# A change to a kernel

A Trainium2 kernel in raw Bass. Each change is traced through the code before it is run; then its result is given, and at the end why.

## The inputs

From the reference program:

~~~python
D_MODEL = 1024
BATCH = 1
SEQ = 1024
DEPTH = 1
DEC_BATCH = 8
DEC_SEQ = 4
PAST_LEN = 8192
PAGE_SIZE = 128
POOL_WIDTH = D_MODEL // 2
POOL_WINDOWS = (2, 4, 8, 16)
N_POOL_GROUPS = len(POOL_WINDOWS)
POOL_GROUP = POOL_WIDTH // N_POOL_GROUPS
POOL_PAD = max(POOL_WINDOWS) - 1
N_HEADS = 8
N_KV_HEADS = 2
HEAD_DIM = 64
GQA_GROUP = N_HEADS // N_KV_HEADS
ATTN_WIDTH = N_HEADS * HEAD_DIM
WINDOW = 128
ATTN_BLOCK = 128
D_FF = 4 * D_MODEL
RMS_EPS = 1e-6
NEG_INF = -1e30
IN_SIZES = (POOL_WIDTH, ATTN_WIDTH, N_KV_HEADS * HEAD_DIM, N_KV_HEADS * HEAD_DIM, D_MODEL, D_MODEL)
IN_SPLITS = tuple(int(s) for s in np.cumsum(IN_SIZES)[:-1])
IN_WIDTH = int(sum(IN_SIZES))
kernel_name = "hybrid_pool_swa_gated_decoder_step"
_drawn_inputs = setup_inputs
def setup_inputs(seed: int = 0) -> dict:
    key = jax.random.key(seed)
    ks = jax.random.split(key, 24)
    f32 = jnp.float32
    nrm = lambda k, shape, s: jax.random.normal(k, shape, f32) * s
    return {
        "x_prompt": nrm(ks[0], (BATCH, SEQ, D_MODEL), 1.0),
        "x_sample": nrm(ks[1], (DEC_BATCH, DEC_SEQ, D_MODEL), 1.0),
        "cache_k": nrm(ks[2], (DEPTH, DEC_BATCH, WINDOW, N_KV_HEADS, HEAD_DIM), 1.0),
        "cache_v": nrm(ks[3], (DEPTH, DEC_BATCH, WINDOW, N_KV_HEADS, HEAD_DIM), 1.0),
        "state_pool": nrm(ks[4], (DEPTH, DEC_BATCH, POOL_PAD, POOL_WIDTH), 1.0),
        "c_prompt": nrm(ks[5], (BATCH, D_MODEL), 1.0),
        "c_sample": nrm(ks[6], (DEC_BATCH, D_MODEL), 1.0),
        "w_ada": nrm(ks[7], (DEPTH, D_MODEL, 6 * D_MODEL), 0.5 * D_MODEL ** -0.5),
        "b_ada": nrm(ks[8], (DEPTH, 6 * D_MODEL), 0.01),
        "norm1_g": 1.0 + nrm(ks[9], (DEPTH, D_MODEL), 0.05),
        "w_in": nrm(ks[10], (DEPTH, D_MODEL, IN_WIDTH), D_MODEL ** -0.5),
        "w_pool": nrm(ks[11], (DEPTH, N_POOL_GROUPS, POOL_GROUP, POOL_GROUP), POOL_GROUP ** -0.5),
        "pool_scale": 1.0 + nrm(ks[12], (DEPTH, POOL_WIDTH), 0.1),
        "attn_sinks": nrm(ks[13], (DEPTH, N_HEADS), 1.0),
        "w_a": nrm(ks[14], (DEPTH, POOL_WIDTH, D_MODEL), POOL_WIDTH ** -0.5),
        "w_b": nrm(ks[15], (DEPTH, ATTN_WIDTH, D_MODEL), ATTN_WIDTH ** -0.5),
        "w_out": nrm(ks[16], (DEPTH, D_MODEL, D_MODEL), D_MODEL ** -0.5),
        "norm2_g": 1.0 + nrm(ks[17], (DEPTH, D_MODEL), 0.05),
        "w_up": nrm(ks[18], (DEPTH, D_MODEL, D_FF), D_MODEL ** -0.5),
        "w_down": nrm(ks[19], (DEPTH, D_FF, D_MODEL), D_FF ** -0.5),
        "final_g": 1.0 + nrm(ks[20], (D_MODEL,), 0.05),
    }
def setup_inputs(seed=0):
    import zlib
    import numpy as np
    out = dict(_drawn_inputs(seed))
    spreads = {}
    factors = {'b_ada': 3.522, 'pool_scale': 3.581, 'attn_sinks': 8.0, 'norm2_g': 2.732}
    for name, (base, spread) in spreads.items():
        noise = np.random.default_rng([zlib.crc32(name.encode()), seed]).standard_normal(out[name].shape)
        drawn = base * np.exp(spread * noise) if base else spread * noise
        out[name] = __import__('jax').numpy.asarray(drawn.astype(out[name].dtype))
    for name, factor in factors.items():
        out[name] = (out[name] * factor).astype(out[name].dtype)
    return out
~~~

## The kernel

This version passes the check below. Parts that the changes do not touch are left out, as marked.

~~~python
import concourse.bass as bass
from concourse import mybir
from contextlib import ExitStack
F32 = mybir.dt.float32
F32R = mybir.dt.float32r
ALU = mybir.AluOpType
ACT = mybir.ActivationFunctionType
AX = mybir.AxisListType
P = 128
D = 1024
DK = D // P
TP = 1024
NB, NT = 8, 4
TS = NB * NT
T = TP + TS
TW = (384, 384, 288)
TC = (0, 384, 768)
TM = max(TW)
BLK = TP // P
# ... lines 20 to 24 left out
NG = 4
# ... lines 26 to 32 left out
Q0, U0, KZ, VZ = 0, 4, 8, 9
Z_ROW = (KZ, VZ, 0, 1, 2, 3, 4, 5, 6, 7)
N_Z, N_G, N_AB, N_O, N_F = 10, 16, 8, 8, 64
W_Z = 0
W_P = W_Z + N_Z
W_G = W_P + 1
W_AB = W_G + N_G
W_O = W_AB + N_AB
W_F = W_O + N_O
N_W = W_F + N_F
def unit_dmas(u):
    if 2 <= u < 6:
        return 2
    return 3 if W_AB <= u < W_O else 1
# ... lines 47 to 52 left out
def wait(eng, sem, value):
    if value > 0:
        eng.wait_ge(sem, value)
class Chain:
    def __init__(self, eng, sem):
        self.eng, self.sem, self.k = eng, sem, 0
    def step(self, ins):
        self.k += 1
        ins.then_inc(self.sem, 1)
        self.eng.wait_ge(self.sem, self.k)
# ... lines 63 to 70 left out
def hybrid_decoder_step(nc, a, outs):
    y_p, y_s, nk_p, nv_p, npool_p, nk_s, nv_s, npool_s = outs
    ctx = ExitStack()
    with ctx:
        def sem(name):
            return ctx.enter_context(nc.semaphore(name))
# ... lines 77 to 85 left out
        ROW = 4 * T
        RA, RB, RC, RD = 0, 8 * ROW, 16 * ROW, 32 * ROW
# ... lines 88 to 108 left out
        pool_s = small("pool_s", [P, NG, NB, PAD + NT])
        inv_cnt = small("inv_cnt", [P, NG, 16])
# ... lines 111 to 125 left out
        pool_last = small("pool_last", [P, NG, PAD])
# ... lines 127 to 137 left out
        pool_tail = at("pool_tail", m_pool + 6144, [P, NG, NB * PAD])
# ... lines 139 to 142 left out
        o_hi = at("o_hi", RA, [P, 4, T], F32R)
        o_lo = at("o_lo", RA + 4 * ROW, [P, 4, T], F32R)
        a_hi = at("a_hi", RB, [P, 4, T], F32R)
# ... lines 146 to 148 left out
        x_in = [at(f"x_in{b}", RB + 4096 * b, [P, D]) for b in range(BLK)] + [at("x_in8", RE + 8192, [P, D])]
        xT = at("xT", RC, [P, DK, T])
        z = at("z", RC, [P, 10, T])
        mg_hi = at("mg_hi", RC, [P, DK, T], F32R)
# ... lines 153 to 170 left out
        vs_lo = at("vs_lo", RE, [P, NB, P], F32R)
        vs_hi = at("vs_hi", RE + 8192, [P, NB, P], F32R)
        kv_out = at("kv_out", RE + 20480, [P, 512])
        qs_hi = at("qs_hi", RE + 22528, [P, 4, TS], F32R)
        qs_lo = at("qs_lo", RE + 23040, [P, 4, TS], F32R)
        vn_hi = at("vn_hi", RE + 23552, [P, P], F32R)
        vn_lo = at("vn_lo", RE + 24064, [P, P], F32R)
        pr = at("pr", RE, [P, 2, G, 2 * P])
        pT = at("pT", RE + 8192, [P, NKV, 2, G * P])
        d_hi = at("d_hi", RE + 16384, [P, T], F32R)
        d_lo = at("d_lo", RE + 20608, [P, T], F32R)
        ada_p = [at(f"ada_p{s}", RD + 17408 * s, [P, DK, 4 * P]) for s in range(2)]
        ks_hi = at("ks_hi", RD, [P, SK], F32R)
        ks_lo = at("ks_lo", RD + 4224, [P, SK], F32R)
        ps = at("ps", RD + 8448, [P, 2, SK])
        pst_hi = at("pst_hi", RD + 17408, [P, 9, P], F32R)
        pst_lo = at("pst_lo", RD + 22016, [P, 9, P], F32R)
        q_hi = at("q_hi", RD, [P, 4, P], F32R)
        q_lo = at("q_lo", RD + 2048, [P, 4, P], F32R)
        k_hi = at("k_hi", RD + 4096, [P, TP], F32R)
        k_lo = at("k_lo", RD + 8192, [P, TP], F32R)
        g_out = at("g_out", RD + 12288, [P, 2, T])
        bias_p = at("bias_p", RD + 20736, [P, NH, 2 * P])
        wp_hi = at("wp_hi", RD + 28928, [P, NG, P], F32R)
        wp_lo = at("wp_lo", RD + 30976, [P, NG, P], F32R)
        g_in = at("g_in", RD, [P, 2, 2, T])
        mt = at("mt", RD + 4 * ROW, [P, 2, 3, TM])
        x_res = at("x_res", RD + 16384, [P, 4, TM])
        sq_t = at("sq_t", RD + 25600, [P, 2, TM])
        nrm2 = at("nrm2", RD + 28672, [P, 2, TM])
        diag2 = at("diag2", RD + 31744, [P, 3, P])
        ff_lo = at("ff_lo", RD, [P, DK, T], F32R)
        wo_at = [None, None] + [RB + 8192 * j for j in range(4)] + [RD, RD + 8192]
        wo_hi = [o and at(f"wo_hi{j}", o, [P, DK, P], F32R) for j, o in enumerate(wo_at)]
        wo_lo = [o and at(f"wo_lo{j}", o + 4096, [P, DK, P], F32R) for j, o in enumerate(wo_at)]
        fin_g = at("fin_g", RW + 12288, [P, D])
        y_sq = at("y_sq", RW + 20480, [P, D])
        y_out = [at("y_out0", m_pool, [P, D]), at("y_out1", m_pool + 4096, [P, D]), at("y_out2", RC, [P, D])]
        psum = ctx.enter_context(nc.psum_tensor("psum", [P, 8, 512], F32))
        gates_d = nc.dram_tensor("gates_scratch", [8, P, 2, T], F32, kind="Internal").ap()
        xT_d = nc.dram_tensor("xT_scratch", [P, DK, T], F32, kind="Internal").ap()
        ready = [sem(f"ready{b}") for b in range(8)]
        free = [sem(f"free{b}") for b in range(8)]
        w_in = [sem("w_in0"), sem("w_in1")]
        w_hi_done, w_lo_done = sem("w_hi_done"), sem("w_lo_done")
        c_in, v_in, s_in, tab_in = sem("c_in"), sem("v_in"), sem("s_in"), sem("tab_in")
        const_done, c_sig, c_silu, pad_done = sem("const_done"), sem("c_sig"), sem("c_silu"), sem("pad_done")
        x_land = [sem(f"x_land{b}") for b in range(9)]
        x_sq, xt_saved = sem("x_sq"), sem("xt_saved")
        ms_done, rms_done, diag_done = sem("ms_done"), sem("rms_done"), sem("diag_done")
        ada_in = [sem(f"ada_in{s}") for s in range(2)]
        ada_rest = [sem(f"ada_rest{s}") for s in range(2)]
        gain_done = sem("gain_done")
        n_tmp, n_hi, h_done, hs_done = sem("n_tmp"), sem("n_hi"), sem("h_done"), sem("hs_done")
        kvc_in, bs_in, bp_in, sent, sent_kv = sem("kvc_in"), sem("bs_in"), sem("bp_in"), sem("sent"), sem("sent_kv")
        pool_done, tail_done = sem("pool_done"), sem("tail_done")
        kv_copied, ks_hi_done, ks_done, qs_done, vs_done = sem("kv_copied"), sem("ks_hi_done"), sem("ks_done"), sem("qs_done"), sem("vs_done")
        ss_nmax, ss_exp, ss_p, pst_hi_done = sem("ss_nmax"), sem("ss_exp"), sem("ss_p"), sem("pst_hi_done")
        qk_hi_done, qk_lo_done = sem("qk_hi_done"), sem("qk_lo_done")
        nmax_done, exp_done, p_done = sem("nmax_done"), sem("exp_done"), sem("p_done")
# ... lines 231 to 238 stand in the diff
        ff_sq, ff_hi_done, ff_lo_done = sem("ff_sq"), sem("ff_hi_done"), sem("ff_lo_done")
        yss_done, yms_done, yr_done, y_done, fg_in = (
            sem("yss_done"), sem("yms_done"), sem("yr_done"), sem("y_done"), sem("fg_in"))
        y_sent = [sem("y_sent0"), sem("y_sent1"), sem("y_sent2")]
        act_c, dve_c, pool_c = sem("act_chain"), sem("dve_chain"), sem("pool_chain")
        banks = Banks()
        take, turn = banks.take, banks.of
        last_of = {}
        def cols(t):
            return slice(TC[t], TC[t] + TW[t])
        def weights(u):
            if u == 0:
                return w0_hi, w0_lo
            if u == W_P:
                return wp_hi, wp_lo
            if W_O + 2 <= u < W_F:
                return wo_hi[u - W_O], wo_lo[u - W_O]
            if u > W_F + 56:
                return wd_hi[u - W_F - 56], wd_lo[u - W_F - 56]
            slot = u % 2 if u < W_P else (u - 1) % 2
            return w_hi[slot], w_lo[slot]
        def held_before(u):
            if u < 3 or u == W_P or W_O + 2 <= u < W_F or u > W_F + 56:
                return None
            return {W_G: 8, W_G + 1: 9, W_F: W_O, W_F + 1: W_O + 1}.get(u, u - 2)
        def blocks_of(t):
            return range(3 * t, 3 * t + 3)
        block = ctx.enter_context(nc.Block())
        @block.tensor
        def _(pe):
            mm = nc.tensor.matmul
            def mm3(out, whi, wlo, rhi, rlo, first, last):
                mm(out, whi, rhi, start=first, stop=False)
                mm(out, whi, rlo, start=False, stop=False)
                return mm(out, wlo, rhi, start=False, stop=last)
            def tile(name, bank, t, u, xhi, xlo, ks=range(DK)):
                whi, wlo = weights(u)
                wait(pe, free[bank], take(bank, name))
                for k in ks:
                    last = mm3(psum[:, bank, 0:TW[t]], whi[:, k, :], wlo[:, k, :], xhi[:, k - ks[0], cols(t)], xlo[:, k - ks[0], cols(t)], k == ks[0], k == ks[-1])
                last.then_inc(ready[bank], 1)
                last_of[u] = name
            def turn_vectors():
                pe.wait_ge(c_silu, 1)
                take(3, "cv")
                for j in range(DK):
                    nc.tensor.transpose(psum[:, 3, 16 * j:16 * j + NC], c_sil[0:NC, j * P:(j + 1) * P], ident[0:NC, 0:NC])
                pe.wait_ge(v_in, 64)
                nc.tensor.transpose(psum[:, 3, P:P + 68], v_row[0:68, :], ident[0:68, 0:68]).then_inc(ready[3], 1)
                pe.wait_ge(s_in, 16)
                take(2, "state")
                for g in range(NG):
                    last = nc.tensor.transpose(psum[:, 2, 120 * g:120 * g + 120], s_row[0:120, g * P:(g + 1) * P], ident[0:120, 0:120])
                last.then_inc(ready[2], 1)
            pe.wait_ge(const_done, 4)
            def spread(g):
                wait(pe, free[g], take(g, ("R", g)))
                pe.wait_ge(diag_done, g + 1)
                n = 3 if g < 2 else 2
                last = mm(psum[:, g, 0:n * P], ones[:, :], diag1[:, 3 * g:3 * g + n, :], start=True, stop=True)
                if g == 2:
                    last = mm(psum[:, g, n * P:TW[2]], ones[0:TS, :], diag1[0:TS, BLK, 0:TS], start=True, stop=True)
                last.then_inc(ready[g], 1)
            for b in range(BLK + 1):
                rows = P if b < BLK else TS
# ... lines 304 to 337 left out
            for k in range(DK):
                if k in (1, 2, 4):
                    pair_rows(k // 2 + 1)
                for s in range(2):
# ... lines 342 to 346 left out
                    for t in range(3):
                        if k == 0:
                            wait(pe, free[3 * s + t], take(3 * s + t, ("z", s, t)))
                        last = mm3(psum[:, 3 * s + t, 0:TW[t]], weights(s)[0][:, k, :], weights(s)[1][:, k, :], h_hi[:, k, cols(t)], h_lo[:, k, cols(t)], k == 0, k == DK - 1)
                        if k == DK - 1:
                            last.then_inc(ready[3 * s + t], 1)
                    last_of[s] = ("z", s, 2)
# ... lines 354 to 367 left out
            def sample_scores(kv):
# ... lines 369 to 371 left out
                for t in range(3):
                    bank = 3 + t
                    wait(pe, free[bank], take(bank, ("ss", kv, t)))
                    mm3(psum[:, bank, 0:TW[t]], qs_hi[h, :, :], qs_lo[h, :, :], ks_hi[h, cols(t)], ks_lo[h, cols(t)], True, True).then_inc(ready[bank], 1)
# ... lines 376 to 453 left out
            def pool_map(g):
                pe.wait_ge(w_lo_done, W_P + 1)
                pe.wait_ge(d_lo_done, g + 1)
                for t in range(3):
                    wait(pe, free[t], take(t, ("pool", g, t)))
                    mm3(psum[:, t, 0:TW[t]], wp_hi[:, g, :], wp_lo[:, g, :], d_hi[:, cols(t)], d_lo[:, cols(t)], True, True).then_inc(ready[t], 1)
            for i in range(BLK):
# ... lines 461 to 476 left out
                if i == 5:
                    pe.wait_ge(tail_done, 1)
                    wait(pe, free[3], take(3, "pool_last"))
                    for g in range(NG):
# ... lines 481 to 483 left out
                    for g in range(NG):
                        last = nc.tensor.transpose(psum[0:NB * PAD, 4, g * P:(g + 1) * P], pool_tail[:, g, :], ident[:, :])
                    last.then_inc(ready[4], 1)
            for j in range(N_AB):
                u = W_AB + j
                pe.wait_ge(w_lo_done, u + 1)
                whi, wlo = weights(u)
                if j == 0:
                    for b0, xhi, xlo, c0 in ((0, a_hi, a_lo, 0), (3, o_hi, o_lo, 4)):
                        for k in range(4):
                            pe.wait_ge(s_lo_done, c0 + k + 1)
                            for t in range(3):
                                if k == 0:
                                    wait(pe, free[b0 + t], take(b0 + t, ("ab", j, b0 // 3, t)))
                                last = mm3(psum[:, b0 + t, 0:TW[t]], whi[:, c0 + k, :], wlo[:, c0 + k, :], xhi[:, k, cols(t)], xlo[:, k, cols(t)], k == 0, k == 3)
                                if k == 3:
                                    last.then_inc(ready[b0 + t], 1)
                    last_of[u] = ("ab", j, 1, 2)
                    continue
                for t in range(3):
                    tile(("ab", j, 1, t), 3 + t, t, u, o_hi, o_lo, range(4, 8))
                    tile(("ab", j, 0, t), t, t, u, a_hi, a_lo, range(4))
            def token_sums(t):
                pe.wait_ge(acc_done, 8 * t + 8)
                wait(pe, free[6], take(6, ("ss2", t)))
                for b in blocks_of(t):
                    n = P if b < BLK else TS
                    last = mm(psum[0:n, 6, b:b + 1], acc[:, b * P:b * P + n], ones[:, 0:1], start=True, stop=True)
                last.then_inc(ready[6], 1)
            def spread2(t):
# ... lines 514 to 517 left out
                if t == 2:
                    last = mm(psum[:, 7, n * P:TW[2]], ones[0:TS, :], diag2[0:TS, 2, 0:TS], start=True, stop=True)
                last.then_inc(ready[7], 1)
            for t in range(3):
                pe.wait_ge(mg_lo_done, 3 * (N_AB - 1) + t + 1)
                for j in range(N_O):
# ... lines 524 to 529 left out
                    tile(("o", t, j), j % 3, t, W_O + j, mg_hi, mg_lo)
# ... lines 531 to 558 left out
            def turn_back(b, bank):
                n = P if b < BLK else TS
                if 2 <= b < BLK:
                    pe.wait_ge(y_done, b - 1)
                for hf in range(2):
                    turns = take(bank + hf, ("y", b, hf))
                    if b < 2 or b == BLK:
# ... lines 566 to 589 left out
        def _(act):
            fn = nc.scalar.activation
            def there(name):
                bank, n = turn[name]
                act.wait_ge(ready[bank], n + 1)
                return free[bank]
            def freed(name):
                bank, n = turn[name]
                act.wait_ge(free[bank], n + 1)
            def split_hi(u):
                act.wait_ge(w_in[u % 2], landed(u))
                if held_before(u) is not None:
                    there(last_of[held_before(u)])
                fn(weights(u)[0][:, 0:(NG if u == W_P else DK), :], w_raw[u % 2][:, 0:(NG if u == W_P else DK), :], ACT.Copy).then_inc(w_hi_done, 1)
            act.dma_start(c_row[0:1, :], a["c_prompt"]).then_inc(c_in, 16)
            act.dma_start(c_row[1:NC, :], a["c_sample"]).then_inc(c_in, 16)
            for r0, n, name in ((0, NMOD, "b_ada"), (NMOD, DK, "norm1_g"), (NMOD + DK, DK, "norm2_g"), (NMOD + 2 * DK, NG, "pool_scale")):
# ... lines 607 to 613 left out
            fn(c_sil[0:NC, :], c_row[0:NC, :], ACT.Sigmoid).then_inc(c_sig, 1)
            def vector_copies():
                act.wait_ge(const_done, 4)
                cv_free = there("cv")
                fn(c_pad[:, :, 0:NC], psum[:, 3, 0:P].rearrange("p (j c) -> p j c", c=16)[:, :, 0:NC], ACT.Copy).then_inc(pad_done, 1)
                fn(vec[:, :], psum[:, 3, P:P + 68], ACT.Copy).then_inc(cv_free, 1)
                state_free = there("state")
                fn(pool_s[:, :, :, 0:PAD], psum[:, 2, 0:480].rearrange("p (g b r) -> p g b r", g=NG, b=NB), ACT.Copy).then_inc(state_free, 1)
            def x_copy(b):
                n = P if b < BLK else TS
                for hf in range(2):
                    done = there(("x", b, hf))
                    fn(xT[:, 4 * hf:4 * hf + 4, b * P:b * P + n], psum[:, 4 + 2 * (b % 2) + hf, :].rearrange("p (j c) -> p j c", c=P)[:, :, 0:n], ACT.Copy).then_inc(done, 1)
            def r_copy(g):
                done = there(("R", g))
                fn(R[:, cols(g)], psum[:, g, 0:TW[g]], ACT.Copy).then_inc(done, 1)
            def row_copy(name, s, before):
# ... lines 631 to 633 left out
                fn(ada_row[:, s, :], psum[:, 6, 0:P], ACT.Copy).then_inc(done, 1)
# ... lines 635 to 643 left out
            r_copy(2)
            split_hi(0)
            for k in range(DK):
                if k in (2, 3, 5):
                    p = (k + 1) // 2 if k > 2 else 1
                    row_copy(("row", p), p % 2, ("turned", p - 2) if p >= 2 else None)
                act.wait_ge(n_tmp, k + 1)
                fn(h_hi[:, k, 0:TP], nrm[:, k % 2, :], ACT.Identity, bias=mod[:, k, 0:1]).then_inc(n_hi, 1)
                if k == 0:
                    split_hi(1)
            split_hi(2)
            def z_copy(u, t):
                done = there(("z", u, t))
                fn(z[:, Z_ROW[u], cols(t)], psum[:, turn["z", u, t][0], 0:TW[t]], ACT.Copy).then_inc(done, 1)
            for u in range(2):
                for t in range(3):
                    z_copy(u, t)
            act.wait_ge(xt_saved, 16)
            act.wait_ge(hs_done, DK // 2)
            act.wait_ge(h_done, DK)
            def sample_exp(kv):
                act.wait_ge(ss_nmax, kv + 1)
                fn(ps[:, kv, :], ps[:, kv, :], ACT.Exp, bias=nmx[:, kv, 0:1], accum_out=rsum[:, kv, 0:1])
                fn(esk[:, kv, 0:1], dsk[:, kv, 0:1], ACT.Exp).then_inc(ss_exp, 1)
            for u in range(2, N_Z):
                if u + 1 == W_P:
                    there(("rest", 7))
                split_hi(u + 1)
                if u == N_Z - 1:
                    split_hi(W_G)
                for t in range(3):
                    i = 3 * (u - 2) + t
                    if i in REST_AT:
                        n = REST_AT[i]
                        row_copy(("rest", n), n % 2, ("rturned", n - 2) if n >= 2 else ("turned", 2 + n))
                    if i == 12:
                        there(("kc", 0))
                        there(("kc", 1))
                        fn(ks_hi[:, 0:NB * WIN].rearrange("p (b k) -> p b k", b=2), psum[:, 3:5, :], ACT.Copy).then_inc(ks_hi_done, 1)
                        fn(ks_hi[:, NB * WIN:SK], z[:, KZ, TP:T], ACT.Copy).then_inc(ks_hi_done, 1)
                        done = there("kv")
                        fn(kv_out[:, 0:256], psum[:, 5, 0:256], ACT.Copy).then_inc(kv_copied, 1)
                        fn(kv_out[0:TS, 256:512], psum[0:TS, 5, 256:512], ACT.Copy).then_inc(done, 1)
                    if i in (16, 18):
                        sample_exp((i - 16) // 2)
                    if i in (19, 21):
                        kv = (i - 19) // 2
                        there(("st", kv, 0))
                        there(("st", kv, 1))
                        if kv:
                            there(("so", 0))
                        fn(pst_hi[:, 0:NB, :].rearrange("p (b k) c -> p b (k c)", b=2), psum[:, 4:6, :], ACT.Copy).then_inc(pst_hi_done, 1)
                        there(("st", kv, 2))
                        fn(pst_hi[0:TS, NB, :], psum[0:TS, 3, 0:P], ACT.Copy).then_inc(pst_hi_done, 1)
                    if i in (20, 22):
                        kv = (i - 20) // 2
                        done = there(("so", kv))
                        h = slice(kv * HD, (kv + 1) * HD)
                        fn(z[h, Q0:Q0 + G, TP:T], psum[h, 6, 0:P].rearrange("p (c t) -> p c t", c=G), ACT.Copy).then_inc(done, 1)
                    z_copy(u, t)
# ... lines 704 to 710 stand in the diff
                for c in range(G):
                    fn(pr[:, kv, c, k0:256], pr[:, kv, c, k0:256], ACT.Exp, bias=nmx[:, kv, c:c + 1], accum_out=rsum[:, kv, c:c + 1])
                fn(esk[:, kv, :], dsk[:, kv, :], ACT.Exp).then_inc(exp_done, 1)
            def pt_copy(i, kv):
                kk0 = 1 if i == 0 else 0
                if i:
                    there(("o", i - 1))
                for kk in range(kk0, 2):
                    done = there(("pt", i, kv, kk))
                    fn(pT[:, kv, kk, :], psum[:, 3 + 2 * kv + kk, :], ACT.Copy).then_inc(done, 1)
            for i in range(BLK):
                u = W_G + 2 * i
                split_hi(u + 1)
                done = there(("v", i))
                fn(v_tok[:, i % 2, :], psum[:, 7, 0:P], ACT.Copy).then_inc(done, 1)
                exps(i, 0)
                gate_copy(i, 0, 0)
                exps(i, 1)
                gate_copy(i, 0, 1)
                gate_copy(i, 0, 2)
                pt_copy(i, 0)
                if 1 <= i < 5:
                    for t in range(3):
                        done = there(("pool", i - 1, t))
                        fn(z[:, U0 + i - 1, cols(t)], psum[:, t, 0:TW[t]], ACT.Identity, scale=vec[:, NMOD + 2 * DK + i - 1:NMOD + 2 * DK + i]).then_inc(done, 1)
                if i < 4:
                    act.wait_ge(pool_done, i + 1)
                    act.wait_ge(sent_kv, 16 * 18)
                    fn(d_hi[:, :], z[:, U0 + i, :], ACT.Copy).then_inc(d_hi_done, 1)
                split_hi(u + 2)
                gate_copy(i, 1, 0)
                pt_copy(i, 1)
                gate_copy(i, 1, 1)
                done = there(("o", i))
                fn(z[:, Q0:Q0 + G, i * P:(i + 1) * P], psum[:, 7, :].rearrange("p (c t) -> p c t", c=G), ACT.Copy).then_inc(done, 1)
                gate_copy(i, 1, 2)
                if i == 5:
                    done = there("pool_last")
# ... lines 749 to 776 stand in the diff
                fn(h2_hi[:, j, TC[t]:TC[t] + n], nrm2[:, j % 2, 0:n], ACT.Identity, bias=mod[:, 3 * DK + j, 0:1]).then_inc(n2_hi, 1)
            def r2_copy(t):
                done = there(("R2", t))
                fn(R[:, cols(t)], psum[:, 7, 0:TW[t]], ACT.Copy).then_inc(done, 1)
            for t in range(3):
                for j in range(N_O):
                    if t == 0 and j + 1 < N_O:
                        if j == 0:
                            there(last_of[W_O - 1])
                        if j == 5:
                            for b in range(6):
                                act.wait_ge(free[b], turn["ab", N_AB - 1, b // 3, b % 3][1] + 1)
                        split_hi(W_O + j + 1)
                    if t == 2 and j in (3, 5):
                        split_hi(W_F + (j - 3) // 2)
                    n = 8 * t + j
                    bank, turns = turn["o", t, j]
                    act.wait_ge(free[bank], turns + 1)
                    wait(act, acc_done, n - 1)
                    fn(sq_t[:, n % 2, 0:TW[t]], x1[:, j, cols(t)], ACT.Square).then_inc(sq_done, 1)
                    if t and j == 1:
                        r2_copy(t - 1)
                    if t and j >= 1:
                        h2_high(t - 1, j - 1)
                if t:
                    h2_high(t - 1, 7)
            def ff_tile(n, f, t):
                bank, _ = turn["up", f, t]
                done = there(("up", f, t))
                wait(act, ff_sq, n - 1)
                wait(act, ff_hi_done, n - 1)
                fn(r_t[:, n % 2, 0:TW[t]], psum[:, bank, 0:TW[t]], ACT.Relu).then_inc(done, 1)
                act.wait_ge(done, turn["up", f, t][1] + 1)
                if f // 16 and f % 16 == 0 and t == 0:
                    there(last_of[W_F + f - 1])
                fn(ff_hi[:, f % 16, cols(t)], r_t[:, n % 2, 0:TW[t]], ACT.Square).then_inc(ff_hi_done, 1)
            n = 0
            for g in range(4):
                if g == 0:
                    for f, t in ((0, 0), (0, 1), (1, 0), (1, 1), (0, 2), (1, 2)):
                        if (f, t) == (1, 0):
                            r2_copy(2)
                            for j in range(DK):
                                h2_high(2, j)
                        if (f, t) == (0, 2):
                            split_hi(W_F + 2)
                        ff_tile(n, f, t)
                        n += 1
                for j in range(2 if g == 0 else 0, 8):
                    split_hi(W_F + 16 * g + j + 1)
                    for t in range(3):
                        ff_tile(n, 16 * g + j, t)
                        n += 1
                if g < 3:
                    for j in range(8):
                        split_hi(W_F + 16 * g + 8 + j + 1)
            there(last_of[W_F + 55])
            for j in range(1, DK):
                split_hi(W_F + 56 + j)
            for b in range(BLK + 1):
                n = P if b < BLK else TS
# ... lines 838 to 843 left out
                fn(y_sq[0:n, :], psum[0:n, bank:bank + 2, :], ACT.Square, accum_out=fin_ss[0:n, b % 3, :]).then_inc(yss_done, 1)
        @block.vector
        def _(dve):
# ... lines 847 to 850 left out
            def there(name):
                bank, n = turn[name]
                dve.wait_ge(ready[bank], n + 1)
                return free[bank]
            def freed(name):
                bank, n = turn[name]
                dve.wait_ge(free[bank], n + 1)
            def split_lo(u):
                whi, wlo = weights(u)
                k = NG if u == W_P else DK
# ... lines 861 to 864 left out
            def square(b):
                n = P if b < BLK else TS
# ... lines 867 to 870 left out
            def mean(g):
# ... lines 872 to 874 left out
                if g == 2:
                    last = ts_(rms[0:TS, BLK:BLK + 1], ssq[0:TS, BLK:BLK + 1], 1.0 / D, EPS, ALU.mult, ALU.add)
                last.then_inc(ms_done, 1)
            def diagonal(g, d, c0, done):
                n = 3 if g < 2 else 2
                last = tt(d[:, c0:c0 + n, :], ident[:, :].unsqueeze(1).to_broadcast([P, n, P]), ssq[:, 3 * g:3 * g + n].unsqueeze(2).to_broadcast([P, n, P]), ALU.mult)
                if g == 2:
                    last = tt(d[0:TS, c0 + 2, 0:TS], ident[0:TS, 0:TS], ssq[0:TS, BLK:BLK + 1].to_broadcast([TS, TS]), ALU.mult)
# ... lines 883 to 914 left out
            for hf in range(2):
                freed(("x", 7, hf))
                freed(("x", 8, hf))
            for g in range(3):
                freed(("R", g))
# ... lines 920 to 933 left out
            def pool_group(g):
                w = 2 << g
                u = z[:, U0 + g, :]
                for t in range(3):
                    freed(("z", 6 + g, t))
# ... lines 939 to 956 left out
            def sample_soft(kv):
                for t in range(3):
                    done = there(("ss", kv, t))
                    bank, n = turn["ss", kv, t]
                    stt(ps[:, kv, cols(t)], psum[:, bank, 0:TW[t]], SCALE, bias_s[:, kv, cols(t)], ALU.mult, ALU.add).then_inc(done, 1)
                for t in range(3):
                    freed(("ss", kv, t))
# ... lines 964 to 995 left out
                    if i in (20, 22):
                        sample_probs_lo((i - 20) // 2)
                    if t == 0:
                        split_lo(u + 1)
                        if u == N_Z - 1:
                            split_lo(W_G)
                    if i == 23:
                        pool_group(0)
            stt(gain2[:, :, :], mod[:, 4 * DK:5 * DK, :], 1.0, vec[:, NMOD + DK:NMOD + 2 * DK].unsqueeze(2).to_broadcast([P, DK, NC]), ALU.add, ALU.mult).then_inc(gain_done, 1)
            def qk_low(i):
                blk = slice(i * P, (i + 1) * P)
                dve.wait_ge(qk_hi_done, i + 1)
                if i == 0:
                    there(("st", 1, 2))
                tt(q_lo[:, :, :], z[:, Q0:Q0 + G, blk], f(q_hi[:, :, :]), ALU.subtract)
                tt(k_lo[:, blk], z[:, KZ, blk], f(k_hi[:, blk]), ALU.subtract).then_inc(qk_lo_done, 1)
            def soft_a(i, kv):
                k0 = P if i == 0 else 0
                dones = [there(("s", i, kv, hf)) for hf in range(2)]
                b0 = 3 + 2 * kv
                for hf in range(2):
                    s_all = psum[:, b0 + hf, :].rearrange("p (c k) -> p c k", k=256)
                    stt(pr[:, kv, 2 * hf:2 * hf + 2, k0:256], s_all[:, :, k0:256], SCALE, bias_p[:, G * kv + 2 * hf:G * kv + 2 * hf + 2, k0:256], ALU.mult, ALU.add).then_inc(dones[hf], 1)
                for hf in range(2):
                    freed(("s", i, kv, hf))
                ch.step(nc.vector.tensor_reduce(mx[:, kv, :], pr[:, kv, :, k0:256], AX.X, ALU.max))
                ch.step(tt(mx[:, kv, :], mx[:, kv, :], sink_p[:, G * kv:G * kv + G], ALU.max))
                ts_(nmx[:, kv, :], mx[:, kv, :], -1.0, None, ALU.mult)
                tt(dsk[:, kv, :], sink_p[:, G * kv:G * kv + G], mx[:, kv, :], ALU.subtract).then_inc(nmax_done, 1)
            def soft_b(i, kv):
                k0 = P if i == 0 else 0
                dve.wait_ge(exp_done, 2 * i + kv + 1)
                ch.step(tt(rden[:, kv, :], rsum[:, kv, :], esk[:, kv, :], ALU.add))
                ch.step(nc.vector.reciprocal(rden[:, kv, :], rden[:, kv, :]))
                tt(pr[:, kv, :, k0:256], pr[:, kv, :, k0:256], rden[:, kv, :].unsqueeze(2).to_broadcast([P, G, 256 - k0]), ALU.mult).then_inc(p_done, 1)
            qk_low(0)
            dve.wait_ge(bp_in, 16)
            for i in range(BLK):
                u = W_G + 2 * i
                soft_a(i, 0)
                soft_a(i, 1)
                split_lo(u + 1)
                soft_b(i, 0)
                soft_b(i, 1)
                if i + 1 < BLK:
                    qk_low(i + 1)
                if i < 3:
                    pool_group(i + 1)
                split_lo(u + 2)
                if i < 4:
                    dve.wait_ge(d_hi_done, i + 1)
                    tt(d_lo[:, :], z[:, U0 + i, :], f(d_hi[:, :]), ALU.subtract).then_inc(d_lo_done, 1)
                if i == 2:
                    nc.vector.tensor_copy(pool_tail[:, :, :].rearrange("p g (b r) -> p g b r", b=NB), pool_s[:, :, :, NT:PAD + NT]).then_inc(tail_done, 1)
            for k in range(8):
                dve.wait_ge(s_hi_done, k + 1)
                src, hi, lo = (z[:, U0 + k, :], a_hi[:, k, :], a_lo[:, k, :]) if k < 4 else (z[:, Q0 + k - 4, :], o_hi[:, k - 4, :], o_lo[:, k - 4, :])
                tt(lo, src, f(hi), ALU.subtract).then_inc(s_lo_done, 1)
            def mg_low(j, t):
                dve.wait_ge(mg_hi_done, 3 * j + t + 1)
# ... lines 1056 to 1062 stand in the diff
                    tt(mt[:, 1, t, 0:TW[t]], psum[:, 3 + t, 0:TW[t]], g_in[:, j % 2, 1, cols(t)], ALU.mult).then_inc(done, 1)
                    done = there(("ab", j, 0, t))
                    tt(mt[:, 0, t, 0:TW[t]], psum[:, t, 0:TW[t]], g_in[:, j % 2, 0, cols(t)], ALU.mult).then_inc(done, 1)
                    if t:
                        mg_low(j, t - 1)
                mg_low(j, 2)
            def add_gated(name, j, t, gate_chunk, res):
                bank, _ = turn[name]
                read = there(name)
                n = min(TW[t], TP - TC[t])
                c0 = TC[t]
                gt = mod[:, gate_chunk + j, :]
                if t == 2:
                    ch.step(tt(smp_t[:, 0, :, :], psum[:, bank, n:TW[2]].rearrange("p (b t) -> p b t", t=NT), gt[:, 1:NC].unsqueeze(2).to_broadcast([P, NB, NT]), ALU.mult))
                    ch.step(tt(x1[:, j, TP:T], smp_t[:, 0, :, :].rearrange("p b t -> p (b t)"), res[:, n:TW[2]], ALU.add))
                stt(x1[:, j, c0:c0 + n], psum[:, bank, 0:n], gt[:, 0:1], res[:, 0:n], ALU.mult, ALU.add).then_inc(read, 1)
            def mean2(t):
                done = there(("ss2", t))
                n = 3 if t < 2 else 2
                last = ts_(rms[:, 3 * t:3 * t + n], psum[:, 6, 3 * t:3 * t + n], 1.0 / D, EPS, ALU.mult, ALU.add)
                if t == 2:
                    last = ts_(rms[0:TS, BLK:BLK + 1], psum[0:TS, 6, BLK:BLK + 1], 1.0 / D, EPS, ALU.mult, ALU.add)
                last.then_inc(done, 1)
                dve.wait_ge(rms2_done, t + 1)
                if t:
                    there(("R2", t - 1))
                diagonal(t, diag2, 0, diag2_done)
            def h2_tmp(t, j):
                n = min(TW[t], TP - TC[t])
                freed(("R2", t))
                wait(dve, h2_done, 8 * t + j - 1)
                stt(nrm2[:, j % 2, 0:n], x1[:, j, TC[t]:TC[t] + n], gain2[:, j, 0:1], R[:, TC[t]:TC[t] + n], ALU.mult, ALU.mult).then_inc(n2_tmp, 1)
            def h2_low(t, j):
                n = min(TW[t], TP - TC[t])
                dve.wait_ge(n2_hi, 8 * t + j + 1)
                stt(h2_lo[:, j, TC[t]:TC[t] + n], nrm2[:, j % 2, 0:n], mod[:, 3 * DK + j, 0:1], f(h2_hi[:, j, TC[t]:TC[t] + n]), ALU.add, ALU.subtract).then_inc(h2_done, 1)
            for t in range(3):
                for j in range(N_O):
                    if t == 0 and j + 1 < N_O:
                        split_lo(W_O + j + 1)
                    if t == 2 and j in (3, 5):
                        split_lo(W_F + (j - 3) // 2)
                    n = 8 * t + j
                    dve.wait_ge(xr_in[n % 4], 16 * (n // 4 + 1))
                    add_gated(("o", t, j), j, t, 2 * DK, x_res[:, n % 4, :])
                    if t and j == 0:
                        mean2(t - 1)
                    if t and j >= 1:
                        h2_tmp(t - 1, j - 1)
                        if j >= 2:
                            h2_low(t - 1, j - 2)
                if t:
                    h2_tmp(t - 1, 7)
                    h2_low(t - 1, 6)
                    h2_low(t - 1, 7)
            def ff_tile(n, f_, t):
                bank, turns = turn["up", f_, t]
                dve.wait_ge(free[bank], turns + 1)
                wait(dve, ff_lo_done, n - 1)
                tt(f_t[:, n % 2, 0:TW[t]], r_t[:, n % 2, 0:TW[t]], r_t[:, n % 2, 0:TW[t]], ALU.mult).then_inc(ff_sq, 1)
                dve.wait_ge(ff_sq, n + 1)
                dve.wait_ge(ff_hi_done, n + 1)
                tt(ff_lo[:, f_ % 16, cols(t)], f_t[:, n % 2, 0:TW[t]], f(ff_hi[:, f_ % 16, cols(t)]), ALU.subtract).then_inc(ff_lo_done, 1)
            n = 0
            mean2(2)
            for g in range(4):
# ... lines 1129 to 1145 left out
                if g < 3:
                    for j in range(8):
                        f_ = 16 * g + 8 + j
                        split_lo(W_F + f_ + 1)
                        for t in range(3):
                            add_gated(("down", f_, t), j, t, 5 * DK, x1[:, j, cols(t)])
            def y_rms(b):
                n = P if b < BLK else TS
                dve.wait_ge(yss_done, b + 1)
                ts_(fin_r[0:n, b % 3, :], fin_ss[0:n, b % 3, :], 1.0 / D, EPS, ALU.mult, ALU.add).then_inc(yms_done, 1)
            def y_block(b):
                n = P if b < BLK else TS
# ... lines 1158 to 1163 left out
            for t in range(3):
                for j in range(DK):
                    if t == 0 and j + 1 < DK:
                        split_lo(W_F + 56 + j + 1)
                    add_gated(("last", t, j), j, t, 5 * DK, x1[:, j, cols(t)])
# ... lines 1169 to 1179 left out
        def _(pool):
# ... lines 1181 to 1185 left out
            def there(name):
                bank, n = turn[name]
                pool.wait_ge(ready[bank], n + 1)
            def freed(name):
                bank, n = turn[name]
                pool.wait_ge(free[bank], n + 1)
# ... lines 1192 to 1198 left out
            def powers(g, done):
                n = 3 if g < 2 else 2
                last = tt(ssq[:, 3 * g:3 * g + n], rms[:, 3 * g:3 * g + n], half[:, 0:n], ALU.pow)
                if g == 2:
                    last = tt(ssq[0:TS, BLK:BLK + 1], rms[0:TS, BLK:BLK + 1], half[0:TS, 0:1], ALU.pow)
# ... lines 1204 to 1217 left out
            freed(("R", 2))
            for hf in range(2):
                freed(("x", 8, hf))
# ... lines 1221 to 1223 left out
            freed(("z", 5, 2))
            ch.step(cp(qs_hi[:, :, :], z[:, Q0:Q0 + G, TP:T]))
            tt(qs_lo[:, :, :], z[:, Q0:Q0 + G, TP:T], f(qs_hi[:, :, :]), ALU.subtract).then_inc(qs_done, 1)
            freed("kv")
            ch.step(cp(vn_hi[0:TS, :], kv_out[0:TS, 3 * P:4 * P]))
            tt(vn_lo[0:TS, :], kv_out[0:TS, 3 * P:4 * P], f(vn_hi[0:TS, :]), ALU.subtract)
            for t in range(3):
                freed(("ss", 1, t))
# ... lines 1232 to 1234 left out
            for i in range(BLK):
# ... lines 1236 to 1239 left out
                cp(q_hi[:, :, :], z[:, Q0:Q0 + G, blk])
                cp(k_hi[:, blk], z[:, KZ, blk]).then_inc(qk_hi_done, 1)
            for j in range(N_AB):
                for t in range(3):
                    freed(("ab", j, 0, t))
                    tt(mt[:, 0, t, 0:TW[t]], mt[:, 0, t, 0:TW[t]], mt[:, 1, t, 0:TW[t]], ALU.add).then_inc(sum_done, 1)
            pool.wait_ge(sent, 16 * 4)
            for t in range(3):
                for j in range(N_O):
# ... lines 1249 to 1251 left out
                    if j == 0:
                        cp(acc[:, cols(t)], sq_t[:, n % 2, 0:TW[t]]).then_inc(acc_done, 1)
                    else:
                        tt(acc[:, cols(t)], acc[:, cols(t)], sq_t[:, n % 2, 0:TW[t]], ALU.add).then_inc(acc_done, 1)
                freed(("ss2", t))
                powers(t, rms2_done)
            freed(("R2", 2))
            norm_samples(x1, gain2, h2_hi, h2_lo, 3 * DK, 0, DK, h2s_done)
            for b in range(BLK + 1):
                n = P if b < BLK else TS
# ... lines 1262 to 1264 left out
        def _(sp):
            def there(name):
                bank, n = turn[name]
                sp.wait_ge(ready[bank], n + 1)
            def freed(name):
                bank, n = turn[name]
                sp.wait_ge(free[bank], n + 1)
# ... lines 1272 to 1276 left out
            def load_unit(u):
# ... lines 1278 to 1285 left out
                elif u == W_P:
                    sp.dma_start(raw[:, 0:NG, :], a["w_pool"][0].rearrange("g c d -> c g d")).then_inc(done, 16)
                elif u < W_AB:
                    i, which = (u - W_G) // 2, (u - W_G) % 2
                    whole(u, w_in_d[:, z0 + which * D + i * P:z0 + which * D + (i + 1) * P])
                elif u < W_O:
                    c = slice((u - W_AB) * P, (u - W_AB + 1) * P)
# ... lines 1293 to 1315 left out
            for b in range(9):
                src = a["x_prompt"][0, b * P:(b + 1) * P, :] if b < BLK else a["x_sample"].rearrange("b t d -> (b t) d")
                sp.dma_start(x_in[b][0:(P if b < BLK else TS), :], src).then_inc(x_land[b], 16)
# ... lines 1319 to 1324 left out
            for hf in range(2):
                freed(("x", 7, hf))
                freed(("x", 8, hf))
# ... lines 1328 to 1350 left out
            freed("kv")
# ... lines 1352 to 1361 left out
            for i in range(BLK):
                for which in range(2):
                    u = W_G + 2 * i + which
                    load_unit(u + 2)
                    for t in range(3):
                        freed(("g", u, t))
                    sp.dma_start(gates_d[i, :, which, :], g_out[:, which, :]).then_inc(g_saved[which], 16)
                if i == 6:
                    freed("pool_last")
                    freed("pool_tail")
                    sp.dma_start(npool_p[0, 0], poolp_out[0:PAD, :]).then_inc(sent, 16)
                    sp.dma_start(npool_s[0].rearrange("b r c -> (b r) c"), pools_out[0:NB * PAD, :]).then_inc(sent, 16)
            def gates_back(j):
                if j >= 2:
                    for br in range(2):
                        for t in range(3):
                            freed(("ab", j - 2, br, t))
                sp.dma_start(g_in[:, j % 2, :, :], gates_d[j]).then_inc(g_back[j % 2], 16)
            for which in range(2):
                sp.wait_ge(g_saved[which], 16 * BLK)
            for kv in range(NKV):
                there(("s", BLK - 1, kv, 1))
            gates_back(0)
            gates_back(1)
            for j in range(2, N_AB):
                load_unit(W_AB + j)
# ... lines 1388 to 1390 left out
            def load_res(t, j):
                n = 8 * t + j
                if n >= 4:
                    freed(("o", (n - 4) // 8, (n - 4) % 8))
                sp.dma_start(x_res[:, n % 4, 0:TW[t]], xT_d[:, j, cols(t)]).then_inc(xr_in[n % 4], 16)
            sp.wait_ge(mg_lo_done, 3 * N_AB)
# ... lines 1397 to 1405 left out
            there(last_of[W_F + 55])
            sp.dma_start(fin_g[:, :], a["final_g"].partition_broadcast(P)).then_inc(fg_in, 16)
            for b in range(BLK + 1):
                sp.wait_ge(y_done, b + 1)
                dst = y_p[0, b * P:(b + 1) * P, :] if b < BLK else y_s.rearrange("b t d -> (b t) d")
                sp.dma_start(dst, y_out[b % 3][0:P if b < BLK else TS, :]).then_inc(y_sent[b % 3], 16)
# ... lines 1412 to 1419 left out
def _shape_tables(np):
# ... lines 1421 to 1434 left out
    inv = np.stack([1.0 / np.minimum(2 << n, pos + 1) for n in range(NG)]).astype(np.float32).reshape(-1)
# ... lines 1436 to 1452 left out
~~~

## The check

Each version is built for the chip and then run in the instruction-level simulator with its race detector on. The run must end, and the outputs must be finite and agree with the reference within bounds. A version can fail by a data race, a semaphore race, a deadlock, NaN or inf, wrong values, a read of memory that it has not written, or a refusal by the build. The simulator fills memory that was never written with NaN and refuses most reads of bytes that still belong to an earlier tile.

## Change 1, to the kernel above

~~~diff
--- before.py
+++ after.py
@@ -231,8 +231,8 @@
         g_saved = [sem("g_saved0"), sem("g_saved1")]
         d_hi_done, d_lo_done = sem("d_hi_done"), sem("d_lo_done")
         s_hi_done, s_lo_done = sem("s_hi_done"), sem("s_lo_done")
-        g_back, sig_done, sum_done, mg_hi_done, mg_lo_done = (
-            [sem("g_back0"), sem("g_back1")], sem("sig_done"), sem("sum_done"), sem("mg_hi_done"), sem("mg_lo_done"))
+        g_back, sum_done, mg_hi_done, mg_lo_done = (
+            [sem("g_back0"), sem("g_back1")], sem("sum_done"), sem("mg_hi_done"), sem("mg_lo_done"))
         xr_in, sq_done, acc_done = [sem(f"xr_in{s}") for s in range(4)], sem("sq_done"), sem("acc_done")
         rms2_done, diag2_done = sem("rms2_done"), sem("diag2_done")
         n2_tmp, n2_hi, h2_done, h2s_done = sem("n2_tmp"), sem("n2_hi"), sem("h2_done"), sem("h2s_done")
@@ -704,7 +704,7 @@
             def gate_copy(i, which, t):
                 done = there(("g", W_G + 2 * i + which, t))
                 wait(act, g_saved[which], 16 * i)
-                fn(g_out[:, which, cols(t)], psum[:, t, 0:TW[t]], ACT.Copy).then_inc(done, 1)
+                fn(g_out[:, which, cols(t)], psum[:, t, 0:TW[t]], ACT.Sigmoid).then_inc(done, 1)
             def exps(i, kv):
                 k0 = P if i == 0 else 0
                 act.wait_ge(nmax_done, 2 * i + kv + 1)
@@ -749,28 +749,6 @@
                     fn(poolp_out[0:PAD, :], psum[0:PAD, 3, :], ACT.Copy).then_inc(done, 1)
                     done = there("pool_tail")
                     fn(pools_out[0:NB * PAD, :], psum[0:NB * PAD, 4, :], ACT.Copy).then_inc(done, 1)
-            def gate_sig(j):
-                act.wait_ge(g_back[j % 2], 16 * (j // 2 + 1))
-                fn(g_in[:, j % 2, :, :], g_in[:, j % 2, :, :], ACT.Sigmoid).then_inc(sig_done, 1)
-            there(last_of[W_AB - 1])
-            for t in range(3):
-                freed(("pool", NG - 1, t))
-            for k in range(4):
-                fn(a_hi[:, k, :], z[:, U0 + k, :], ACT.Copy).then_inc(s_hi_done, 1)
-            freed(("o", BLK - 1))
-            for k in range(4):
-                fn(o_hi[:, k, :], z[:, Q0 + k, :], ACT.Copy).then_inc(s_hi_done, 1)
-            split_hi(W_AB + 1)
-            gate_sig(0)
-            act.wait_ge(s_lo_done, 8)
-            for j in range(N_AB):
-                if j:
-                    split_hi(W_AB + j + 1)
-                for t in range(3):
-                    act.wait_ge(sum_done, 3 * j + t + 1)
-                    fn(mg_hi[:, j, cols(t)], mt[:, 0, t, 0:TW[t]], ACT.Copy).then_inc(mg_hi_done, 1)
-                if j + 1 < N_AB:
-                    gate_sig(j + 1)
             def h2_high(t, j):
                 n = min(TW[t], TP - TC[t])
                 act.wait_ge(n2_tmp, 8 * t + j + 1)
@@ -1056,7 +1034,7 @@
                 tt(mg_lo[:, j, cols(t)], mt[:, 0, t, 0:TW[t]], f(mg_hi[:, j, cols(t)]), ALU.subtract).then_inc(mg_lo_done, 1)
             for j in range(N_AB):
                 split_lo(W_AB + j + 1)
-                dve.wait_ge(sig_done, j + 1)
+                dve.wait_ge(g_back[j % 2], 16 * (j // 2 + 1))
                 for t in range(3):
                     done = there(("ab", j, 1, t))
                     wait(dve, mg_lo_done, 3 * j + t - 2)
~~~

### Trace

1. Inventory of the diff, in order.
- Hunk 1 drops the semaphore `sig_done` and its slot in the tuple. `g_back`, `sum_done`, `mg_hi_done` and `mg_lo_done` stay.
- Hunk 2 changes `gate_copy` from `ACT.Copy` to `ACT.Sigmoid`, reading PSUM banks 0 to 2 and writing `g_out[:, which, cols(t)]`.
- Hunk 3 removes from the scalar stream `gate_sig`, and also `there(last_of[W_AB - 1])`, the `freed(("pool", NG - 1, t))` waits, the four `a_hi` copies, `freed(("o", BLK - 1))`, the four `o_hi` copies, `split_hi(W_AB + 1)`, `act.wait_ge(s_lo_done, 8)`, and the whole `for j in range(N_AB)` loop with its `split_hi(W_AB + j + 1)` and `mg_hi` copies.
- Hunk 4 makes the vector engine wait on `g_back[j % 2]` instead of `sig_done`.

2. Hunk 1. The tuple has four names and four values after the edit. The printed uses of `sig_done` were the increment in `gate_sig` and the wait in the vector loop, and both are gone. It unpacks cleanly.

3. Hunk 2, legality and values. The operand is a float32 PSUM read and a float32 SBUF write on the scalar engine, just as before, so the operand rules are the same. Sigmoid is elementwise, so applying it before the trip through `gates_d` gives the same numbers as applying it after. Is `g_out` still guarded? `wait(act, g_saved[which], 16 * i)` stands before the write: for i = 0 there is no wait, for i = 3 it is 48, for i = 7 it is 112. Each block issues one save per `which`, so these values are reached. The alternation with `ACT.Exp` in `exps` can cost table loads, since the Trainium skill's ScalarE page lists separate exp and sigmoid sets and says a compiler pass places the loads. That concerns time, not values.

4. Hunk 4. Slot j % 2 receives one DMA of 16 per use: j = 0 needs 16 on `g_back[0]`, j = 1 needs 16 on `g_back[1]`, j = 4 needs 48 on `g_back[0]`, j = 7 needs 64 on `g_back[1]`. The DMA for j is issued only after `freed(("ab", j - 2, br, t))` for both branches and three tiles, so two DMAs on one slot are not in flight together once the vector engine has consumed the previous one. The value `16 * (j // 2 + 1)` is therefore the full count for that DMA. This hunk holds by itself.

5. Hunk 3, what the removed block produced. Its increments were:
- `s_hi_done`: 4 from `a_hi[:, k, :]` and 4 from `o_hi[:, k, :]`, total 8.
- `w_hi_done`: one for `split_hi(W_AB + 1)`, and seven for j = 1 to 7 (`W_AB + 2` to `W_AB + 8`, that is up to `W_O`), total 8.
- `mg_hi_done`: 3 for each of 8 values of j, total 24.
- `sig_done`: 8, no longer needed.
Question: does anything else now supply the first three? The hunks add no `.then_inc` on any of them. The added lines are only the tuple, the Sigmoid line and the `g_back` wait. As the hunk shows the entire old block with a minus sign and nothing in its place, the copies are gone, not moved.

6. Could another engine's left-out lines already increment `s_hi_done`? Those lines did not change. The previous version's 8 increments match exactly the consumer `for k in range(8): dve.wait_ge(s_hi_done, k + 1)`, with `k < 4` for `a` and the rest for `o`. An extra unseen source of increments would have let the vector engine subtract `f(hi)` before the scalar engine wrote `hi`. Since that code passed the race check, the eight scalar copies were the source.

7. Run the streams up to that point. Scalar: at i = 7, u = W_G + 14, `split_hi(u + 1)` is W_G + 15 and `split_hi(u + 2)` is W_AB. The loop then ends with `gate_copy(7, 1, 2)`. All of this is present, so `w_hi_done` gets through W_AB. Vector: at i = 7, `split_lo(u + 2)` likewise covers W_AB, and then the stream arrives at `dve.wait_ge(s_hi_done, 1)` with the semaphore at 0.

8. Tensor engine: the AB loop at j = 0 passes `pe.wait_ge(w_lo_done, W_AB + 1)` after the vector's `split_lo(W_AB)`. It then meets `pe.wait_ge(s_lo_done, c0 + k + 1)` with c0 = 0, k = 0, a wait for 1. `s_lo_done` is incremented only behind the vector wait of step 7, by `tt(lo, src, f(hi), ALU.subtract).then_inc(s_lo_done, 1)`. So no matmul of `("ab", 0, 0, 0)` issues.

9. Does the scalar stream run ahead and break something before the stall? Its next printed code is `for t in range(3): for j in range(N_O)`. At t = 0, j = 0 it does `there(last_of[W_O - 1])`, a wait on `ready` of the bank of the last AB tile, `("ab", 7, 0, 2)` on bank 2. The tensor engine reaches that only after AB unit 7. The scalar engine stops here before touching `sq_t` or the `wo` buffers.

10. The others. GpSimd: `freed(("ab", 0, 0, 0))` waits for a vector multiply that is never issued. Sync: `gates_back(0)` and `gates_back(1)` issue after the `g_saved` waits of 128 on each semaphore and `there(("s", 7, 1, 1))`, all reachable. For j = 2, `load_unit(W_AB + 2)` has its slot waits among the left-out lines, but the shown `pool.wait_ge`, `sp.wait_ge(mg_lo_done, 3 * N_AB)` and `y_done` waits cannot be met. Sync's own progress cannot raise `s_hi_done`.

11. Is there a race before the stall? The `g_back` DMAs write `g_in` at RD to RD + 16896, where `q_hi`, `k_hi` and part of `g_out` lie. The save waits and the last score wait stand as before the change. The removed scalar waits guarded the removed scalar work and, through `s_hi_done`, the vector engine's writes of `a_lo` and `o_lo`, which stay behind the unmet wait of step 7. The scalar writes that remain before the stall keep the same footprint as before, so no new unordered access shows.

12. Even if the vector wait were satisfied, `mg_low` would need `mg_hi_done` at 3 * j + t + 1 with no increments left, and `split_lo(W_AB + 1)` would lack its scalar half. So there is a second break behind the first, of the same kind.

13. Weighing. The Sigmoid move and the `g_back` wait trace clean. The removed `s_hi_done` increments leave vector, tensor, scalar and GpSimd in permanent waits on every schedule, before any final output block is written. The forecast is a deadlock, met first at `dve.wait_ge(s_hi_done, 1)`, with no race or wrong value seen ahead of it.

Verdict before the run: it deadlocks (chance of passing: 2 in 100).

### Result

The version deadlocked.

~~~text
DeadlockException: Deadlock detected!
simulate(): machine quiescent with 26 timeline(s) still parked — deadlock:
  core 0 I-10351: parked on SemWait { wait: SyncWait { sync_type: semaphore, id: 102, ant_name: Some("ready2"), wait_mode: sem_ge_imm, wait_value: Some(39), wait_reg: None }, receive_overhead_ns: 4 }
  core 0 I-11961: parked on SemWait { wait: SyncWait { sync_type: semaphore, id: 176, ant_name: Some("s_hi_done"), wait_mode: sem_ge_imm, wait_value: Some(1), wait_reg: None }, receive_overhead_ns: 7 }
  core 0 I-13589: parked on SemWait { wait: SyncWait { sync_type: semaphore, id: 108, ant_name: Some("free0"), wait_mode: sem_ge_imm, wait_value: Some(31), wait_reg: None }, receive_overhead_ns: 35 }
[cut]
~~~

## Trying a fix

Steps 5 to 7 found this: `s_hi_done` parked at 1 is the vector wait left without its scalar copies. The cut message also parks `ready2` at 39 and `free0` at 31, as in steps 9 and 10. The repair restores hunk 3's block without `gate_sig`, covering step 12 too.

~~~diff
--- before.py
+++ after.py
@@ -750,4 +750,20 @@
                     done = there("pool_tail")
                     fn(pools_out[0:NB * PAD, :], psum[0:NB * PAD, 4, :], ACT.Copy).then_inc(done, 1)
+            there(last_of[W_AB - 1])
+            for t in range(3):
+                freed(("pool", NG - 1, t))
+            for k in range(4):
+                fn(a_hi[:, k, :], z[:, U0 + k, :], ACT.Copy).then_inc(s_hi_done, 1)
+            freed(("o", BLK - 1))
+            for k in range(4):
+                fn(o_hi[:, k, :], z[:, Q0 + k, :], ACT.Copy).then_inc(s_hi_done, 1)
+            split_hi(W_AB + 1)
+            act.wait_ge(s_lo_done, 8)
+            for j in range(N_AB):
+                if j:
+                    split_hi(W_AB + j + 1)
+                for t in range(3):
+                    act.wait_ge(sum_done, 3 * j + t + 1)
+                    fn(mg_hi[:, j, cols(t)], mt[:, 0, t, 0:TW[t]], ACT.Copy).then_inc(mg_hi_done, 1)
             def h2_high(t, j):
                 n = min(TW[t], TP - TC[t])
~~~

The block again supplies 8 increments of `s_hi_done`, 8 of `w_hi_done` and 24 of `mg_hi_done`, in the old order. The sigmoid stays in `gate_copy`, and the vector engine takes `g_in` straight from its DMA. The refill of a slot follows the multiplies that read it, so the `g_back` counts stay ordered. The remaining risk is a left-out line that relied on the removed sigmoid pass; the printed lines show none. Chance of passing: 93 in 100.

The patched version passed the check.

The run confirms that the restored copies, weight splits and `mg_hi` loop end the deadlock, and that the early sigmoid and the direct `g_back` wait hold together with them; the patched version was not run on a chip, and no run tested either hunk alone. The patch cures the fault and gives up no part of the change's aim. Its forecast rested the remaining risk on left-out lines, and the pass shows no trouble from them.

## Why change 1 failed

The deciding rule comes from the code: a wait needs its increments. Before the change, the scalar engine's copies into `a_hi` and `o_hi` supplied them, and the waits ahead of those copies guarded the copies. A chip would hang too (not run). The Trainium skill's page on debugging hangs names an unsatisfiable set of semaphore waits as a usual cause.

The trace in hindsight. The forecast was right. Step 5 decided it by listing the increments that left with the block, and steps 7 to 9 followed them to the stalls.

Step 10 overreaches with "the shown `pool.wait_ge`" among waits that "cannot be met". That wait is on `sent` for 64. Two of its increments are printed in the sync loop at i = 6, before the stall, and the others may be in left-out lines. GpSimd simply never gets to it.

Step 6 reasons about left-out lines from the earlier pass; the result settles that doubt, because no unseen line raised `s_hi_done`. The second break in step 12 is gone from the patched version, which restores `mg_hi_done` and the weight splits.

To carry over. When a change deletes lines, list every increment in them and find the waits on it that remain, on any engine. Each of those waits needs another source for its count.
